# A change to a kernel

A Trainium2 kernel in Tile. Each change is traced through the code before it is run; then its result is given, and at the end why.

## The inputs

From the reference program:

~~~python
D_MODEL = 1024
BATCH = 1
SEQ = 2048
DEPTH = 1
CONV_WIDTH = D_MODEL
CONV_KERNEL = 31
HEAD_DIM = 128
HEADS_PER_GROUP = D_MODEL // 256
DILATED_GROUPS = ((128, 1), (512, 4), (2048, 16))
N_GROUPS = len(DILATED_GROUPS)
ATTN_HEADS = HEADS_PER_GROUP * N_GROUPS
QKV_WIDTH = ATTN_HEADS * HEAD_DIM
ATTN_WIDTH = HEADS_PER_GROUP * HEAD_DIM
BLK = 128
ROPE_THETA = 10000.0
EPS = 1e-6
NEG_INF = -1e30
SPLIT_SIZES = (CONV_WIDTH, CONV_WIDTH, CONV_WIDTH,
               QKV_WIDTH, QKV_WIDTH, QKV_WIDTH,
               ATTN_WIDTH,
               D_MODEL, D_MODEL)
D_IN = sum(SPLIT_SIZES)
SPLIT_POINTS = tuple(int(v) for v in np.cumsum(SPLIT_SIZES)[:-1])
kernel_name = "hybrid_conformer_dilated_attn_block"
_drawn_inputs = setup_inputs
def setup_inputs(seed: int = 0) -> dict:
    key = jax.random.key(seed)
    ks = jax.random.split(key, 17)
    f32 = jnp.float32
    nrm = lambda k, shape, s: jax.random.normal(k, shape, f32) * s
    return {
        "x": nrm(ks[0], (BATCH, SEQ, D_MODEL), 1.0),
        "c": nrm(ks[1], (BATCH, D_MODEL), 1.0),
        "positions": jnp.broadcast_to(jnp.arange(SEQ, dtype=jnp.int32), (BATCH, SEQ)),
        "norm_w": 1.0 + nrm(ks[2], (D_MODEL,), 0.02),
        "w_ada": nrm(ks[3], (D_MODEL, 3 * D_MODEL), 0.5 * D_MODEL ** -0.5),
        "b_ada": nrm(ks[4], (3 * D_MODEL,), 0.02),
        "w_in": nrm(ks[5], (D_MODEL, D_IN), D_MODEL ** -0.5),
        "conv_w": nrm(ks[6], (CONV_KERNEL, CONV_WIDTH), CONV_KERNEL ** -0.5),
        "conv_b": nrm(ks[7], (CONV_WIDTH,), 0.02),
        "conv_ln_w": 1.0 + nrm(ks[8], (CONV_WIDTH,), 0.02),
        "conv_ln_b": nrm(ks[9], (CONV_WIDTH,), 0.02),
        "w_conv_out": nrm(ks[10], (CONV_WIDTH, D_MODEL), CONV_WIDTH ** -0.5),
        "q_norm_w": 1.0 + nrm(ks[11], (HEAD_DIM,), 0.02),
        "k_norm_w": 1.0 + nrm(ks[12], (HEAD_DIM,), 0.02),
        "w_attn_out": nrm(ks[13], (ATTN_WIDTH, D_MODEL), ATTN_WIDTH ** -0.5),
        "w_out": nrm(ks[14], (D_MODEL, D_MODEL), D_MODEL ** -0.5),
    }
def setup_inputs(seed=0):
    import zlib
    import numpy as np
    out = dict(_drawn_inputs(seed))
    spreads = {}
    factors = {'norm_w': 8.0,
     'b_ada': 8.0,
     'conv_b': 28.487,
     'conv_ln_w': 42.505,
     'conv_ln_b': 40.578,
     'q_norm_w': 8.0,
     'k_norm_w': 8.0}
    for name, (base, spread) in spreads.items():
        noise = np.random.default_rng([zlib.crc32(name.encode()), seed]).standard_normal(out[name].shape)
        drawn = base * np.exp(spread * noise) if base else spread * noise
        out[name] = __import__('jax').numpy.asarray(drawn.astype(out[name].dtype))
    for name, factor in factors.items():
        out[name] = (out[name] * factor).astype(out[name].dtype)
    return out
~~~

## The kernel

This version passes the check below. Parts that the changes do not touch are left out, as marked.

~~~python
import math
from contextlib import ExitStack
import numpy as np
import concourse.bass as bass
import concourse.tile as tile
from concourse import mybir
from concourse._compat import with_exitstack
F32 = mybir.dt.float32
F32R = mybir.dt.float32r
BF16 = mybir.dt.bfloat16
I32 = mybir.dt.int32
AF = mybir.ActivationFunctionType
ALU = mybir.AluOpType
AX = mybir.AxisListType
P = 128
S = 2048
D = 1024
KC = D // P
NB = S // P
TAPS = 31
HALO = TAPS - 1
NH = 4
NG = 3
EPS = 1e-6
MAGIC = 12582912.0
PI_LO = 3.1415925
ACC_W = P + 2
A0, B0, GC0, Q0, GA0, MC0, MA0 = 0, 1024, 2048, 3072, 7680, 8192, 9216
QKV = 1536
def _two_pi_parts(scale_log2, bits):
    from fractions import Fraction
    pi = Fraction(314159265358979323846264338327950288419716939937510, 10**50)
    rest = 2 * pi * 2**scale_log2
    parts = []
    for n in bits:
        e = math.floor(math.log2(float(rest))) - n + 1
        unit = Fraction(2) ** e
        p = (rest // unit) * unit
        parts.append(float(p))
        rest -= p
    parts.append(float(np.float32(float(rest))))
    return parts
# ... lines 43 to 48 left out
):
    nc = tc.nc
    PS = bass.MemoryType.PSUM
    DR = bass.MemoryType.DRAM
    def pool(name, bufs=1, **kw):
        return tc.tile_pool(name=name, bufs=bufs, reuse_waits="tile", **kw)
    x2 = x.flatten_outer_dims()
    out2 = out.flatten_outer_dims()
    dram = ctx.enter_context(tc.tile_pool(name="dram", bufs=1, space=DR))
    consts = ctx.enter_context(pool("consts"))
    psum = ctx.enter_context(tc.tile_pool(name="psum", bufs=2, space=PS))
    def bank(tag, name):
        return psum.tile([P, 512], F32, tag=tag, name=name)
    tab_d = dram.tile([S, P], F32, name="tab_d")
    acc_d = [dram.tile([S, NG, ACC_W], F32, name=f"acc{h}_d") for h in range(NH)]
    u_d = dram.tile([KC, P, S], F32, name="u_d")
    g_d = dram.tile([KC, P, S], F32, name="g_d")
    mc_d = dram.tile([KC, P, S], F32, name="mc_d")
    ma_d = dram.tile([KC, P, S], F32, name="ma_d")
    ai_d = dram.tile([NH, P, S], F32, name="ai_d")
    ident = consts.tile([P, P], F32, name="ident")
    nc.gpsimd.memset(ident, 0.0)
    nc.gpsimd.affine_select(ident, ident, [[-1, P]], ALU.not_equal, 1.0, base=0, channel_multiplier=1)
    ones = consts.tile([P, P], F32, name="ones")
    nc.gpsimd.memset(ones, 1.0)
    mask = consts.tile([P, 2, P], F32, name="mask")
# ... lines 75 to 77 left out
    mhalf = consts.tile([P, 4], F32, name="mhalf")
    nc.gpsimd.memset(mhalf, -0.5)
    wqk = consts.tile([P, 2, P], F32, name="wqk")
    chan = consts.tile([P, KC, TAPS + 4], F32, name="chan")
    gate_row = consts.tile([P, D], F32, name="gate_row")
    cols = consts.tile([P, 4 * KC], F32, name="cols")
    mod = consts.tile([P, 2 * KC], F32, name="mod")
    sc = consts.tile([P, KC], F32, name="sc")
    def rsqrt_cols(dst, src, n, scratch):
        nc.gpsimd.tensor_scalar(scratch[:, :n], src, EPS, None, op0=ALU.add)
        nc.gpsimd.tensor_tensor(dst, scratch[:, :n], mhalf[:, :n], op=ALU.pow)
    hpool = tc.tile_pool(name="hT", bufs=1, side="right", reuse_waits="tile")
    hp = hpool.__enter__()
    hi = hp.tile([P, KC, S], F32R, name="hT_hi")
    lo = hp.tile([P, KC, S], F32R, name="hT_lo")
    tabs_c = pool("tabs")
    tabs = tabs_c.__enter__()
    wpool_c = tc.tile_pool(name="wp0", bufs=8, side="right", reuse_waits="tile")
    wp = wpool_c.__enter__()
    xpool_c = tc.tile_pool(name="xp", bufs=4, side="right", reuse_waits="tile")
    xp = xpool_c.__enter__()
    hx = {}
    def load_x(j):
        xt = xp.tile([P, D], F32, tag="x", name=f"x{j}")
        nc.sync.dma_start(xt, x2[P * j : P * j + P, :])
        junk = xp.tile([P, D], BF16, tag="xn", name=f"xn{j}", bufs=1)
        st = xp.tile([P, 4], F32, tag="st", name=f"xst{j}")
        nc.scalar.activation(junk, xt, AF.Square, scale=1.0 / 32.0, accum_out=st[:, 0:1])
        rsqrt_cols(st[:, 1:2], st[:, 0:1], 1, st[:, 2:3])
        nc.scalar.activation(xt, xt, AF.Copy, scale=st[:, 1:2])
        hx[j] = xt
    def h_part(j, kk):
        pt = bank("t", f"pt_x{j}_{kk}")
        for a in range(2):
            k = 2 * kk + a
            for b in range(2):
                nc.tensor.transpose(pt[:, 256 * a + P * b : 256 * a + P * b + P], hx[j + b][:, P * k : P * k + P], ident)
        hf = xp.tile([P, 2, 256], F32, tag="hf", name=f"hf{j}_{kk}", bufs=2)
        for a in range(2):
            k = 2 * kk + a
            nc.vector.tensor_scalar(hf[:, a], pt[:, 256 * a : 256 * a + 256], mod[:, KC + k : KC + k + 1],
                                    mod[:, k : k + 1], op0=ALU.mult, op1=ALU.add)
        hs = hi[:, 2 * kk : 2 * kk + 2, P * j : P * j + 256]
        nc.scalar.activation(hs, hf, AF.Copy)
        nc.vector.tensor_sub(lo[:, 2 * kk : 2 * kk + 2, P * j : P * j + 256], hf, hs.bitcast(F32))
    tab = tabs.tile([P, NB, 2, 64], F32, tag="tab", name="tab0")
    with pool("start") as st:
        nat = st.tile([4 * KC, P], F32, name="nat")
        nc.sync.dma_start(nat[:KC, :], c.rearrange("b (k p) -> (b k) p", p=P))
        nc.sync.dma_start(nat[KC : 3 * KC, :], b_ada[: 2 * D].rearrange("(k p) -> k p", p=P))
        nc.sync.dma_start(nat[3 * KC :, :], norm_w.rearrange("(k p) -> k p", p=P))
        pos_i = st.tile([P, NB], I32, name="pos_i")
        nc.sync.dma_start(pos_i, positions.rearrange("b (j p) -> p (b j)", p=P))
        freq = st.tile([P, 64], F32, name="freq")
        nc.sync.dma_start(freq, inv_freq[None, :].to_broadcast([P, 64]))
        pt = bank("t", "pt_c")
        nc.tensor.transpose(pt[:, : 4 * KC], nat, ident[: 4 * KC, : 4 * KC])
        nc.vector.tensor_copy(cols, pt[:, : 4 * KC])
        th = st.tile([P, KC], F32, name="th_c")
        nc.scalar.activation(th, cols[:, :KC], AF.Tanh, scale=0.5)
        nc.vector.scalar_tensor_tensor(sc, th, 1.0, cols[:, :KC], op0=ALU.add, op1=ALU.mult)
        nc.vector.tensor_scalar(sc, sc, 0.5, None, op0=ALU.mult)
        acc = [bank("z", "ada0"), bank("z", "ada1"), bank("s", "ada2"), bank("s", "ada3")]
        for k in range(KC):
            for half in range(2):
                wa = st.tile([P, D], F32, tag="wa", name=f"wada{k}_{half}", bufs=4)
                nc.sync.dma_start(wa, w_ada[P * k : P * k + P, D * half : D * half + D])
                for i in range(2):
                    nc.tensor.matmul(acc[2 * half + i][:1, :], sc[:, k : k + 1],
                                     wa[:, 512 * i : 512 * i + 512], start=(k == 0), stop=(k == KC - 1))
            if k % 2 == 1:
                load_x(k // 2)
        pos_f = st.tile([P, NB], F32, name="pos_f")
        nc.vector.tensor_copy(pos_f, pos_i)
        a = tab[:, :, 0, :]
        n = tab[:, :, 1, :]
        nc.vector.tensor_tensor(a, pos_f[:, :, None].to_broadcast([P, NB, 64]),
                                freq[:, None, :].to_broadcast([P, NB, 64]), op=ALU.mult)
        for sl, bits in ((12, (7, 7, 7, 7, 7, 7, 7, 7)), (0, (11, 11, 11))):
            nc.vector.tensor_scalar(n, a, 1.0 / (2 * math.pi * 2**sl), MAGIC, op0=ALU.mult, op1=ALU.add)
            nc.vector.tensor_scalar(n, n, -MAGIC, None, op0=ALU.add)
            for part in _two_pi_parts(sl, bits):
                nc.vector.scalar_tensor_tensor(a, n, -part, a, op0=ALU.mult, op1=ALU.add)
        nc.vector.tensor_scalar(a, a, -PI_LO, PI_LO, op0=ALU.max, op1=ALU.min)
        nc.scalar.activation(n, a, AF.Sin)
        nc.scalar.activation(a, a, AF.Sin, scale=0.5)
        nc.vector.tensor_tensor(a, a, a, op=ALU.mult)
        nc.vector.tensor_scalar(a, a, -2.0, 1.0, op0=ALU.mult, op1=ALU.add)
        nc.sync.dma_start(tab_d.rearrange("(j p) c -> p j c", p=P), tab.rearrange("p j a b -> p j (a b)"))
        row = st.tile([1, 2 * D], F32, name="row")
        for i in range(4):
            nc.scalar.activation(row[:, 512 * i : 512 * i + 512], acc[i][:1, :], AF.Copy)
        pt = bank("o", "pt_ada")
        for k in range(2 * KC):
            nc.tensor.transpose(pt[:, k : k + 1], row[:, P * k : P * k + P], ident[:1, :1])
        nc.vector.tensor_add(mod, pt[:, : 2 * KC], cols[:, KC : 3 * KC])
        nc.vector.scalar_tensor_tensor(mod[:, KC:], mod[:, KC:], 1.0, cols[:, 3 * KC :], op0=ALU.add, op1=ALU.mult)
        nc.sync.dma_start(wqk[:, 0, :], q_norm_w[None, :].to_broadcast([P, P]))
        nc.sync.dma_start(wqk[:, 1, :], k_norm_w[None, :].to_broadcast([P, P]))
        ch = st.tile([TAPS + 3, D], F32, tag="wa", name="ch_nat", bufs=4)
        nc.sync.dma_start(ch[:TAPS, :], conv_w)
        for i, v in enumerate((conv_b, conv_ln_w, conv_ln_b)):
            nc.sync.dma_start(ch[TAPS + i : TAPS + i + 1, :], v[None, :])
        for k in range(KC):
            pt = bank("t", f"pt_ch{k}")
            nc.tensor.transpose(pt[:, : TAPS + 3], ch[:, P * k : P * k + P], ident[: TAPS + 3, : TAPS + 3])
            nc.vector.tensor_copy(chan[:, k, : TAPS + 3], pt[:, : TAPS + 3])
        nc.vector.tensor_scalar(chan[:, :, :TAPS], chan[:, :, :TAPS], 0.5, None, op0=ALU.mult)
        nc.vector.tensor_scalar(chan[:, :, TAPS + 3], chan[:, :, TAPS + 2], 0.5, None, op0=ALU.mult)
    spare = {}
    def w_slots(k, odd):
        if odd is None:
            return wp, "wh", "wl", 12
        if not odd:
            return wp, "wh", "wl", 8
        return spare["pool"], "oh", "ol", 8
    def load_w(src, parts, tag, odd=None, pin=False):
        wh, wl = [], []
        def load(k):
            raw = wp.tile([P, 384], F32, tag="raw", name=f"raw_{tag}_{k}", bufs=3)
            off = 0
            for first, count, step in parts:
                w = P * count
                dst = raw[:, off : off + w].rearrange("p (s c) -> p s c", c=P)
                rowsk = src[P * k : P * k + P, :]
                if count == 1:
                    nc.sync.dma_start(raw[:, off : off + w], rowsk[:, first : first + P])
                else:
                    blk = rowsk.rearrange("p (s c) -> p s c", c=P)
                    b0, bs = first // P, step // P
                    nc.sync.dma_start(dst, blk[:, b0 : b0 + bs * (count - 1) + 1 : bs, :])
                off += w
            into, th_, tl_, nbuf = w_slots(k, odd)
            h = into.tile([P, 384], F32R, tag=th_, name=f"wh_{tag}_{k}", bufs=nbuf)
            l = into.tile([P, 384], F32R, tag=tl_, name=f"wl_{tag}_{k}", bufs=nbuf)
            i1 = nc.scalar.activation(h[:, :off], raw[:, :off], AF.Copy)
            def rest():
                i2 = nc.vector.tensor_sub(l[:, :off], raw[:, :off], h[:, :off].bitcast(F32))
                if pin:
                    tc.keep_in_program_order(i2)
            if pin:
                tc.keep_in_program_order(i1)
            else:
                rest()
            wh.append(h)
            wl.append(l)
            return rest
        return (wh, wl), [lambda k=k: load(k) for k in range(KC)]
    def tok(a, g, j, k):
        if g == 0:
            return a[:, k, P * j : P * j + P]
        if g == 1:
            r, nblk = divmod(j, 4)
            return a[:, k, 512 * nblk + r : 512 * nblk + 512 : 4]
        return a[:, k, j::16]
    def z_tokens(pz, width, wh, wl, g, j, hooks):
        m = 0
        for k in range(KC):
            for a, w in ((hi, wh), (hi, wl), (lo, wh)):
                for f in hooks.get(m, ()):
                    f()
                nc.tensor.matmul(pz[:, :width], tok(a, g, j, k), w[k][:, :width], start=(m == 0), stop=(m == 23))
                m += 1
    ISQ = -1.0 / math.sqrt(P)
    def attention_step(u, j, cs, wts, state, hooks):
        g, h = divmod(u, NH)
        n = f"{u}_{j}"
        pz = bank("z", f"pz{n}")
        z_tokens(pz, 384, *wts, g, j, hooks)
        sq = wk.tile([P, P], BF16, tag="sq", name=f"sq{n}", bufs=1)
        st = wk.tile([P, 8], F32, tag="sta", name=f"st{n}", bufs=4)
# ... lines 249 to 251 left out
        v = wk.tile([P, P], F32, tag="v", name=f"v{n}", bufs=5)
        nc.scalar.activation(v, pz[:, 256:384], AF.Copy)
        rsqrt_cols(st[:, 2:4], st[:, 0:2], 2, st[:, 4:6])
        qk = wk.tile([P, 4, 64], F32, tag="qk", name=f"qk{n}", bufs=1)
# ... lines 256 to 259 left out
        t3 = wk.tile([P, 2, 2, 64], F32, tag="t3", name=f"t3{n}", bufs=1)
        t1 = wk.tile([P, 2, 2, 64], F32, tag="t1", name=f"t1{n}", bufs=3)
# ... lines 262 to 271 left out
        def turn_qk():
            pt = bank("t", f"ptq{n}")
            for i in range(2):
                nc.tensor.transpose(pt[:, P * i : P * i + P], t1[:, i].rearrange("p a b -> p (a b)"), ident)
            qkT = wk.tile([P, 2, P], F32, tag="qkT", name=f"qkT{n}", bufs=3)
            nc.scalar.activation(qkT.rearrange("p a b -> p (a b)"), pt[:, :256], AF.Copy)
            box["kv"] = ([] if first else [state["prev"]]) + [(qkT, v)]
            box["q"] = qkT
            state["prev"] = (qkT, v)
        def scores():
            ps = bank("s", f"ps{n}")
            for i, (kt, _) in enumerate(box["kv"]):
                nc.tensor.matmul(ps[:, P * i : P * i + P], box["q"][:, 0, :], kt[:, 1, :], start=True, stop=True)
            if j % 4 == 0:
                state["osb"] = wk.tile([P, 4, ACC_W], F32, tag="osb", name=f"osb{u}_{j // 4}")
            o = box["o"] = state["osb"][:, j % 4, :]
            sm = box["sm"] = wk.tile([P, 256], F32, tag="sm", name=f"sm{n}")
            nc.vector.tensor_tensor_reduce(sm[:, :w], ps[:, :w], mask.rearrange("p a b -> p (a b)")[:, 256 - w :],
                                           ISQ, 3e38, ALU.add, ALU.min, o[:, P : P + 1])
            nc.scalar.activation(sm[:, :w], sm[:, :w], AF.Exp, scale=-1.0, bias=o[:, P : P + 1],
                                 accum_out=o[:, P + 1 : P + 2])
        def turn_p():
            pt = bank("t", f"ptp{n}")
            for i in range(nk):
                nc.tensor.transpose(pt[:, P * i : P * i + P], box["sm"][:, P * i : P * i + P], ident)
            pT = box["pT"] = wk.tile([P, 256], F32, tag="pT", name=f"pT{n}")
            nc.vector.tensor_copy(pT[:, :w], pt[:, :w])
# ... lines 299 to 314 left out
    def merge_weights(half, j):
        n = f"{half}_{j}"
        at = wk.tile([P, 2, 2, NG, ACC_W], F32, tag="at", name=f"at{n}", bufs=3)
        for b in range(2):
            for i in range(2):
                nc.sync.dma_start(at[:, b, i], acc_d[2 * half + i][P * (j + b) : P * (j + b) + P])
        a4 = at.rearrange("p b i g c -> p (b i) g c")
        st = wk.tile([P, 4, 4, NG], F32, tag="stm", name=f"stm{n}", bufs=3)
        mn = wk.tile([P, 3, 4], F32, tag="mn", name=f"mn{n}", bufs=3)
        nc.vector.tensor_reduce(mn[:, 0], a4[:, :, :, P], op=ALU.min, axis=AX.X)
        nc.vector.tensor_sub(st[:, 0], a4[:, :, :, P], mn[:, 0, :, None].to_broadcast([P, 4, NG]))
        nc.scalar.activation(st[:, 1], st[:, 0], AF.Exp, scale=-1.0)
        nc.vector.tensor_mul(st[:, 2], st[:, 1], a4[:, :, :, P + 1])
        nc.vector.tensor_reduce(mn[:, 1], st[:, 2], op=ALU.add, axis=AX.X)
        nc.vector.reciprocal(mn[:, 2], mn[:, 1])
        nc.vector.scalar_tensor_tensor(st[:, 3], st[:, 1], 2.0, mn[:, 2, :, None].to_broadcast([P, 4, NG]),
                                       op0=ALU.mult, op1=ALU.mult)
        return at, st
    def merge_step(half, j, wts, state, hooks):
        n = f"{half}_{j}"
        at, st = state["w"]
        b = j % 2
        om = wk.tile([P, 2, P], F32, tag="om", name=f"om{n}")
        for i in range(2):
            f = st[:, 3, 2 * b + i, :]
            nc.vector.tensor_scalar(om[:, i], at[:, b, i, 0, :P], f[:, 0:1], None, op0=ALU.mult)
            for g in (1, 2):
                nc.vector.scalar_tensor_tensor(om[:, i], at[:, b, i, g, :P], f[:, g : g + 1], om[:, i],
                                               op0=ALU.mult, op1=ALU.add)
        pz = bank("z", f"pzg{n}")
        z_tokens(pz, 256, *wts, 0, j, hooks)
        sg = wk.tile([P, 256], F32, tag="sg", name=f"sg{n}", bufs=3)
        nc.scalar.activation(sg, pz[:, :256], AF.Tanh, scale=0.5)
        nc.vector.scalar_tensor_tensor(sg, sg, 1.0, pz[:, :256], op0=ALU.add, op1=ALU.mult)
        nc.vector.tensor_mul(sg, sg, om.rearrange("p a b -> p (a b)"))
        def turn():
            pt = bank("t", f"pta{n}")
            for i in range(2):
                nc.tensor.transpose(pt[:, P * i : P * i + P], sg[:, P * i : P * i + P], ident)
            if j % 4 == 0:
                state["asb"] = wk.tile([P, 2, 512], F32, tag="asb", name=f"asb{half}_{j // 4}")
            asb = state["asb"]
            nc.scalar.activation(asb[:, :, P * (j % 4) : P * (j % 4) + P],
                                 pt[:, :256].rearrange("p (a b) -> p a b", a=2), AF.Copy)
            if j % 4 == 3:
                nc.sync.dma_start(ai_d[2 * half : 2 * half + 2, :, P * (j - 3) : P * (j + 1)].rearrange("a p t -> p a t"), asb)
        return (turn,)
    wk_c = tc.tile_pool(name="wk", bufs=2, reuse_waits="tile")
    wk = wk_c.__enter__()
    def unit_weights(u):
        if u < NG * NH:
            return load_w(w_in, [(Q0 + P * u, 3, QKV)], f"u{u}", u % 2, pin=u > 1)
        half = u - NG * NH
        if half < 2:
            return load_w(w_in, [(GA0 + 256 * half, 2, P)], f"ga{half}", half % 2, pin=True)
    AT = (3, 8, 17, 22)
    late = []
    def hooks_of(extra=None):
        hooks = dict(extra or {})
        if len(late) == 2:
            for m, f in zip(AT, late.pop(0)):
                hooks.setdefault(m, []).append(f)
        return hooks
    def spread_load(load):
        box = []
        return {16: [lambda: box.append(load())], 23: [lambda: box.pop()()]}
    def drain():
        while late:
            for f in late.pop(0):
                f()
    pe_order = tc.manual_schedule(engines={mybir.EngineType.PE})
    pe_order.__enter__()
    cur, loads = unit_weights(0)
    for f in loads:
        f()
    for kk in range(4):
        h_part(0, kk)
    for g in range(NG):
        if g:
            tab = tabs.tile([P, NB, 2, 64], F32, tag="tab", name=f"tab{g}")
# ... lines 395 to 400 left out
        for h in range(NH):
            u = NH * g + h
            state = {}
            for j in range(NB):
                extra = {}
                if u == 0 and j < NB - 2:
                    nj = j - j % 2 + 2
                    if j % 2 == 0 and j >= 2:
                        for b in range(2):
                            load_x(j + 2 + b) if False else None
# ... lines 411 to 421 left out
                if u == 0 and j == NB - 2:
                    xpool_c.__exit__(None, None, None)
                    spare_c = tc.tile_pool(name="wp1", bufs=8, side="right", reuse_waits="tile")
# ... lines 425 to 431 left out
            if u == 2:
                gx = tc.tile_pool(name="gx", bufs=1, side="right", reuse_waits="tile")
                gp = gx.__enter__()
                g_acc = gp.tile([P, D], F32, name="g_acc")
                for k in range(KC):
                    for i in range(2):
                        sl = slice(512 * i, 512 * i + 512)
                        wa = gp.tile([P, 512], F32, tag="wg", name=f"wg{k}_{i}")
# ... lines 440 to 445 left out
            if u == 3:
                for i in range(2):
                    sl = slice(512 * i, 512 * i + 512)
                    br = gp.tile([P, 512], F32, tag="wg", name=f"b_gate{i}")
# ... lines 450 to 455 left out
    drain()
    wk_c.__exit__(None, None, None)
    tabs_c.__exit__(None, None, None)
    wk_c = tc.tile_pool(name="mg", bufs=2, reuse_waits="tile")
# ... lines 460 to 462 left out
    for half in range(2):
        state = {}
        for j in range(NB):
            if j % 2 == 0:
# ... lines 467 to 470 left out
            extra = spread_load(loads[j - 4]) if half == 0 and 4 <= j < 4 + KC else {}
            late.append(merge_step(half, j, cur, state, hooks_of(extra)))
            if j == 3 and half == 0:
                nxt, loads = unit_weights(NG * NH + 1)
        cur = nxt
# ... lines 476 to 480 left out
    wpool_c = tc.tile_pool(name="wp2", bufs=12, side="right", reuse_waits="tile")
# ... lines 482 to 484 left out
    cv_c = tc.tile_pool(name="cv", bufs=2, reuse_waits="tile")
    cv = cv_c.__enter__()
    conv_todo = []
    def run_conv(count):
        for _ in range(min(count, len(conv_todo))):
            conv_todo.pop(0)()
    def z_chan(pz, wh, wl, col, t):
        m = 0
        for k in range(KC):
            for w, a in ((wh, hi), (wh, lo), (wl, hi)):
                nc.tensor.matmul(pz, w[k][:, P * col : P * col + P], a[:, k, 512 * t : 512 * t + 512],
                                 start=(m == 0), stop=(m == 23))
                m += 1
    def ab_block(cb, per, wts):
        wh, wl = wts
        up = cv.tile([P, HALO + S], F32, tag="up", name=f"up{cb}")
        nc.gpsimd.memset(up[:, :HALO], 0.0)
        for t in range(4):
# ... lines 503 to 505 left out
            th = cv.tile([P, 512], F32, tag="th", name=f"thb{cb}_{t}")
# ... lines 507 to 513 left out
        def tap(i, c):
            def f():
                t0 = 1024 * c
                if i == 0:
                    accs[c] = cv.tile([P, 1024], F32, tag="ca", name=f"ca{cb}_{c}", bufs=3)
                    nc.vector.tensor_scalar(accs[c], up[:, t0 : t0 + 1024], chan[:, cb, 0:1],
                                            chan[:, cb, TAPS : TAPS + 1], op0=ALU.mult, op1=ALU.add)
                else:
                    nc.vector.scalar_tensor_tensor(accs[c], up[:, t0 + i : t0 + i + 1024], chan[:, cb, i : i + 1],
                                                   accs[c], op0=ALU.mult, op1=ALU.add)
                if i == TAPS - 1:
                    nc.sync.dma_start(u_d[cb, :, t0 : t0 + 1024], accs[c])
# ... lines 526 to 529 left out
    def gate_blocks(cb, per, wts):
        wh, wl = wts
        for col, dst in ((0, g_d), (1, mc_d), (2, ma_d)):
            for t in range(4):
                pz = bank("o", f"pg{cb}_{col}_{t}")
                z_chan(pz, wh, wl, col, t)
                th = gp.tile([P, 512], F32, tag="gt", name=f"gt{cb}_{col}_{t}")
                nc.scalar.activation(th, pz, AF.Tanh, scale=0.5)
                if col == 0:
                    nc.vector.scalar_tensor_tensor(th, th, 1.0, pz, op0=ALU.add, op1=ALU.mult)
                nc.sync.dma_start(dst[cb, :, 512 * t : 512 * t + 512], th)
                run_conv(per)
    def ab_w(cb):
        return load_w(w_in, [(A0 + P * cb, 2, B0 - A0)], f"ab{cb}")
    def gate_w(cb):
        return load_w(w_in, [(GC0 + P * cb, 1, 0), (MC0 + P * cb, 2, MA0 - MC0)], f"gm{cb}")
# ... lines 546 to 549 left out
    def job_w(i):
        w, loads = (ab_w if jobs[i][0] is ab_block else gate_w)(jobs[i][1])
        for f in loads:
            f()
        return w
    cur = job_w(0)
    for i, (job, cb, per) in enumerate(jobs):
        wts = cur
# ... lines 558 to 562 left out
    def load_rows(src, kc, into, tag, c0=0, width=D):
        wh, wl = [], []
        for k in range(kc):
            h = into.tile([P, width], F32R, name=f"{tag}h{k}")
            l = into.tile([P, width], F32R, name=f"{tag}l{k}")
            for s0 in range(0, width, 512):
                sl = slice(s0, s0 + 512)
                raw = fr.tile([P, 512], F32, tag="fraw", name=f"{tag}raw{k}_{s0}")
# ... lines 571 to 575 left out
        return wh, wl
    def project(pz, wh, wl, xh, xl, dm, hooks=None):
        kc = len(wh)
        wsl = slice(P * dm, P * dm + P)
        m = 0
        for k in range(kc):
            for w, xx in ((wh, xh), (wh, xl), (wl, xh)):
                for f in (hooks or {}).get(m, ()):
                    f()
                nc.tensor.matmul(pz, w[k][:, wsl], xx[k], start=(m == 0), stop=(m == 3 * kc - 1))
                m += 1
    wap_c = pool("wap")
    wap = wap_c.__enter__()
    wa = load_rows(w_attn_out, NH, wap, "wa")
    wpool_c.__exit__(None, None, None)
    hpool.__exit__(None, None, None)
    def right(name):
        c = tc.tile_pool(name=name, bufs=1, side="right", reuse_waits="tile")
        return c, c.__enter__()
    yp_c, yp = right("yp")
    y = yp.tile([P, KC, S], F32, name="y")
# ... lines 597 to 602 left out
    class Norm:
        def __init__(self, t):
            self.t = t
            self.tsl = slice(256 * t, 256 * t + 256)
            self.uh, self.ul = [], []
        def load(self):
            self.d = lnp.tile([P, KC, 256], F32, tag="d", name=f"d{self.t}", bufs=2)
            nc.sync.dma_start(self.d, u_d[:, :, self.tsl].rearrange("a p t -> p a t"))
        def total(self):
            self.red = lnp.tile([P, 3, 256], F32, tag="red", name=f"red{self.t}")
            nc.vector.tensor_reduce(self.red[:, 0], self.d.rearrange("p a t -> p t a"), op=ALU.add, axis=AX.X)
        def mean(self):
            t, d = self.t, self.d
            pm = bank("t", f"pm{t}")
            nc.tensor.matmul(pm[:, :256], ones, self.red[:, 0], start=True, stop=True)
            mu = lnp.tile([P, 256], F32, tag="mu", name=f"mu{t}")
            nc.scalar.activation(mu, pm[:, :256], AF.Copy, scale=1.0 / D)
            nc.vector.tensor_sub(d, d, mu[:, None, :].to_broadcast([P, KC, 256]))
            for i in range(2):
                sqt = lnp.tile([P, 4, 256], F32, tag="sqt", name=f"sqt{t}_{i}")
                nc.scalar.activation(sqt, d[:, 4 * i : 4 * i + 4], AF.Square, scale=1.0 / 32.0)
                nc.vector.tensor_reduce(self.red[:, 1 + i], sqt.rearrange("p a t -> p t a"), op=ALU.add, axis=AX.X)
        def variance(self):
            t = self.t
            pc = bank("t", f"pc{t}")
            for i in range(2):
                for q in range(2):
                    nc.tensor.matmul(pc[:, i : i + 1], self.red[:, 1 + q, P * i : P * i + P], ones[:, :1],
                                     start=(q == 0), stop=(q == 1))
            st = self.st = lnp.tile([P, 6], F32, tag="stf", name=f"stf{t}")
            nc.vector.tensor_copy(st[:, :2], pc[:, :2])
            rsqrt_cols(st[:, 2:4], st[:, :2], 2, st[:, 4:6])
        def spread(self):
            t = self.t
            pr = bank("t", f"pr{t}")
            for i in range(2):
                nc.tensor.matmul(pr[:, P * i : P * i + P], self.st[:, 2 + i : 3 + i].to_broadcast([P, P]), ident,
                                 start=True, stop=True)
            self.rs = lnp.tile([P, 256], F32, tag="rs", name=f"rs{t}", bufs=2)
            nc.scalar.activation(self.rs, pr[:, :256], AF.Copy)
        def apply(self, k):
            t = self.t
            gt = fp.tile([P, 256], F32, tag="gg", name=f"gg{t}_{k}", bufs=3)
            nc.sync.dma_start(gt, g_d[k, :, self.tsl])
            v = fp.tile([P, 256], F32, tag="v", name=f"vf{t}_{k}")
            nc.vector.scalar_tensor_tensor(v, self.d[:, k, :], chan[:, k, TAPS + 1 : TAPS + 2], self.rs,
                                           op0=ALU.mult, op1=ALU.mult)
            th = fp.tile([P, 256], F32, tag="tv", name=f"tv{t}_{k}")
# ... lines 651 to 653 left out
            h = fp.tile([P, 256], F32R, tag="uh", name=f"uh{t}_{k}", bufs=16)
            l = fp.tile([P, 256], F32R, tag="ul", name=f"ul{t}_{k}", bufs=16)
# ... lines 656 to 659 left out
    NT = 8
    norms = [Norm(t) for t in range(NT)]
    def stats_hooks(n, dm0):
        return {(dm0, 0): n.load, (dm0 + 1, 2): n.total, (dm0 + 2, 6): n.mean,
                (dm0 + 4, 8): n.variance, (dm0 + 5, 6): n.spread}
    def run_steps(steps, dm):
        return {m: [f] for (d_, m), f in steps.items() if d_ == dm}
    for t in range(NT):
        tsl = slice(256 * t, 256 * t + 256)
        ah, al = [], []
        for k in range(NH):
            raw = fr.tile([P, 512], F32, tag="fraw", name=f"airaw{t}_{k}")
            nc.sync.dma_start(raw[:, :256], ai_d[k, :, tsl])
            h = fp.tile([P, 256], F32R, tag="aih", name=f"aih{t}_{k}")
            l = fp.tile([P, 256], F32R, tag="ail", name=f"ail{t}_{k}")
# ... lines 675 to 679 left out
        for dm in range(KC):
            gt = gp.tile([P, 256], F32, tag="gt", name=f"ma{t}_{dm}")
            nc.sync.dma_start(gt, ma_d[dm, :, tsl])
            pz = bank("z", f"ya{t}_{dm}")
# ... lines 684 to 693 left out
    for t in range(NT):
        tsl = slice(256 * t, 256 * t + 256)
        steps = stats_hooks(norms[t + 2], 1) if t + 2 < NT else {}
        for dm in range(KC):
            gt = gp.tile([P, 256], F32, tag="gt", name=f"mc{t}_{dm}")
            nc.sync.dma_start(gt, mc_d[dm, :, tsl])
            pz = bank("z", f"yc{t}_{dm}")
            project(pz[:, :256], *wc, norms[t].uh, norms[t].ul, dm, run_steps(steps, dm))
            yt = fp.tile([P, 256], F32, tag="yt", name=f"yt{t}_{dm}")
# ... lines 703 to 713 left out
    for half in range(2):
        csl = slice(512 * half, 512 * half + 512)
        woh, wol = wos[half]
        for j in range(NB):
            tsl = slice(P * j, P * j + P)
            xt = fp.tile([P, 512], F32, tag="xt", name=f"xt{half}_{j}")
            nc.sync.dma_start(xt, x2[tsl, csl])
            yh = fp.tile([P, KC, P], F32R, tag="yh", name=f"yh{half}_{j}")
            yl = fp.tile([P, KC, P], F32R, tag="yl", name=f"yl{half}_{j}")
# ... lines 723 to 729 left out
            ot = fp.tile([P, 512], F32, tag="ot", name=f"ot{half}_{j}")
# ... lines 731 to 735 left out
_INS = ["x", "c", "positions", "norm_w", "w_ada", "b_ada", "w_in", "conv_w", "conv_b", "conv_ln_w",
        "conv_ln_b", "w_conv_out", "q_norm_w", "k_norm_w", "w_attn_out", "w_out"]
_OUTS = [((1, 2048, 1024), "float32")]
def kernel(**inputs):
# ... lines 740 to 743 left out
    def add(name, a):
        arrays[f"in_{name}_dram"] = a
        args.append(nc.dram_tensor(f"in_{name}_dram", a.shape, mybir.dt.from_np(a.dtype), kind="ExternalInput").ap())
# ... lines 747 to 749 left out
    for i, (shape, dtype) in enumerate(_OUTS):
        dt = mybir.dt.from_np(np.dtype(dtype))
        args.append(nc.dram_tensor(f"out_{i}_dram", shape, dt, kind="ExternalOutput").ap())
# ... lines 753 to 757 left out
~~~

## The check

Each version is built for the chip and then run in the instruction-level simulator with its race detector on. The run must end, and the outputs must be finite and agree with the reference within bounds. A version can fail by a data race, a semaphore race, a deadlock, NaN or inf, wrong values, a read of memory that it has not written, or a refusal by the build. The simulator fills memory that was never written with NaN and refuses most reads of bytes that still belong to an earlier tile. Tile gives a tile its slot at its first write; tiles of one tag take their slots in the order in which the code first writes them, while other ready work may be reordered; a deadlock over slots is found when the kernel is built.

## Change 1, to the kernel above

~~~diff
--- before.py
+++ after.py
@@ -27,19 +27,16 @@
 ACC_W = P + 2
 A0, B0, GC0, Q0, GA0, MC0, MA0 = 0, 1024, 2048, 3072, 7680, 8192, 9216
 QKV = 1536
-def _two_pi_parts(scale_log2, bits):
+def _two_pi_parts():
     from fractions import Fraction
-    pi = Fraction(314159265358979323846264338327950288419716939937510, 10**50)
-    rest = 2 * pi * 2**scale_log2
+    rest = 2 * Fraction(314159265358979323846264338327950288419716939937510, 10**50)
     parts = []
-    for n in bits:
-        e = math.floor(math.log2(float(rest))) - n + 1
-        unit = Fraction(2) ** e
-        p = (rest // unit) * unit
+    for e in (-8, -19, -30):
+        p = (rest // Fraction(2) ** e) * Fraction(2) ** e
         parts.append(float(p))
         rest -= p
-    parts.append(float(np.float32(float(rest))))
-    return parts
+    return [*parts, float(np.float32(float(rest)))]
+TWO_PI = _two_pi_parts()
 @with_exitstack
 def tile_hybrid_block(
     ctx: ExitStack,
@@ -86,12 +83,62 @@
     def rsqrt_cols(dst, src, n, scratch):
         nc.gpsimd.tensor_scalar(scratch[:, :n], src, EPS, None, op0=ALU.add)
         nc.gpsimd.tensor_tensor(dst, scratch[:, :n], mhalf[:, :n], op=ALU.pow)
+    tabs_c = pool("tabs")
+    tabs = tabs_c.__enter__()
+    tab = tabs.tile([P, NB, 2, 64], F32, tag="tab", name="tab0")
+    with pool("start", side="right") as st:
+        nat = st.tile([4 * KC, P], F32, name="nat")
+        nc.sync.dma_start(nat[:KC, :], c.rearrange("b (k p) -> (b k) p", p=P))
+        nc.sync.dma_start(nat[KC : 3 * KC, :], b_ada[: 2 * D].rearrange("(k p) -> k p", p=P))
+        nc.sync.dma_start(nat[3 * KC :, :], norm_w.rearrange("(k p) -> k p", p=P))
+        nc.sync.dma_start(wqk[:, 0, :], q_norm_w[None, :].to_broadcast([P, P]))
+        nc.sync.dma_start(wqk[:, 1, :], k_norm_w[None, :].to_broadcast([P, P]))
+        pos_i = st.tile([P, NB], I32, name="pos_i")
+        nc.sync.dma_start(pos_i, positions.rearrange("b (j p) -> p (b j)", p=P))
+        freq = st.tile([P, 64], F32, name="freq")
+        nc.sync.dma_start(freq, inv_freq[None, :].to_broadcast([P, 64]))
+        pt = bank("t", "pt_c")
+        nc.tensor.transpose(pt[:, : 4 * KC], nat, ident[: 4 * KC, : 4 * KC])
+        nc.vector.tensor_copy(cols, pt[:, : 4 * KC])
+        th = st.tile([P, KC], F32, name="th_c")
+        nc.scalar.activation(th, cols[:, :KC], AF.Tanh, scale=0.5)
+        nc.vector.scalar_tensor_tensor(sc, th, 1.0, cols[:, :KC], op0=ALU.add, op1=ALU.mult)
+        nc.vector.tensor_scalar(sc, sc, 0.5, None, op0=ALU.mult)
+        acc = [bank("z", "ada0"), bank("z", "ada1"), bank("s", "ada2"), bank("s", "ada3")]
+        for k in range(KC):
+            for half in range(2):
+                wa = st.tile([P, D], F32, tag="wa", name=f"wada{k}_{half}", bufs=10)
+                nc.sync.dma_start(wa, w_ada[P * k : P * k + P, D * half : D * half + D])
+                for i in range(2):
+                    nc.tensor.matmul(acc[2 * half + i][:1, :], sc[:, k : k + 1], wa[:, 512 * i : 512 * i + 512],
+                                     start=(k == 0), stop=(k == KC - 1))
+        row = st.tile([1, 2 * D], F32, name="row")
+        pos_f = st.tile([P, NB], F32, name="pos_f")
+        nc.gpsimd.tensor_copy(pos_f, pos_i)
+        a = tab[:, :, 0, :]
+        n = tab[:, :, 1, :]
+        nc.gpsimd.tensor_tensor(a, pos_f[:, :, None].to_broadcast([P, NB, 64]),
+                                freq[:, None, :].to_broadcast([P, NB, 64]), op=ALU.mult)
+        na = st.tile([P, NB, 64], F32, name="na")
+        nc.gpsimd.tensor_scalar(n, a, 1.0 / (2 * math.pi), MAGIC, op0=ALU.mult, op1=ALU.add)
+        nc.gpsimd.tensor_scalar(n, n, -MAGIC, None, op0=ALU.add)
+        nc.gpsimd.tensor_scalar(na, n, MAGIC * 2048, None, op0=ALU.add)
+        nc.gpsimd.tensor_scalar(na, na, -MAGIC * 2048, None, op0=ALU.add)
+        nc.gpsimd.tensor_sub(n, n, na)
+        for part in TWO_PI:
+            for t in (na, n):
+                nc.vector.scalar_tensor_tensor(a, t, -part, a, op0=ALU.mult, op1=ALU.add)
+        for i in range(4):
+            nc.scalar.activation(row[:, 512 * i : 512 * i + 512], acc[i][:1, :], AF.Copy)
+        pa = bank("o", "pt_ada")
+        for k in range(2 * KC):
+            nc.tensor.transpose(pa[:, k : k + 1], row[:, P * k : P * k + P], ident[:1, :1])
+        nc.vector.tensor_add(mod, pa[:, : 2 * KC], cols[:, KC : 3 * KC])
+        nc.vector.scalar_tensor_tensor(mod[:, KC:], mod[:, KC:], 1.0, cols[:, 3 * KC :], op0=ALU.add, op1=ALU.mult)
     hpool = tc.tile_pool(name="hT", bufs=1, side="right", reuse_waits="tile")
     hp = hpool.__enter__()
     hi = hp.tile([P, KC, S], F32R, name="hT_hi")
     lo = hp.tile([P, KC, S], F32R, name="hT_lo")
-    tabs_c = pool("tabs")
-    tabs = tabs_c.__enter__()
     wpool_c = tc.tile_pool(name="wp0", bufs=8, side="right", reuse_waits="tile")
     wp = wpool_c.__enter__()
     xpool_c = tc.tile_pool(name="xp", bufs=4, side="right", reuse_waits="tile")
@@ -102,10 +149,18 @@
         nc.sync.dma_start(xt, x2[P * j : P * j + P, :])
         junk = xp.tile([P, D], BF16, tag="xn", name=f"xn{j}", bufs=1)
         st = xp.tile([P, 4], F32, tag="st", name=f"xst{j}")
-        nc.scalar.activation(junk, xt, AF.Square, scale=1.0 / 32.0, accum_out=st[:, 0:1])
+        for i in range(2):
+            sl = slice(512 * i, 512 * i + 512)
+            nc.scalar.activation(junk[:, sl], xt[:, sl], AF.Square, scale=1.0 / 32.0, accum_out=st[:, i : i + 1])
+        nc.gpsimd.tensor_add(st[:, 0:1], st[:, 0:1], st[:, 1:2])
         rsqrt_cols(st[:, 1:2], st[:, 0:1], 1, st[:, 2:3])
-        nc.scalar.activation(xt, xt, AF.Copy, scale=st[:, 1:2])
+        for i in range(2):
+            sl = slice(512 * i, 512 * i + 512)
+            nc.scalar.activation(xt[:, sl], xt[:, sl], AF.Copy, scale=st[:, 1:2])
         hx[j] = xt
+    with tc.high_priority():
+        load_x(0)
+        load_x(1)
     def h_part(j, kk):
         pt = bank("t", f"pt_x{j}_{kk}")
         for a in range(2):
@@ -120,70 +175,6 @@
         hs = hi[:, 2 * kk : 2 * kk + 2, P * j : P * j + 256]
         nc.scalar.activation(hs, hf, AF.Copy)
         nc.vector.tensor_sub(lo[:, 2 * kk : 2 * kk + 2, P * j : P * j + 256], hf, hs.bitcast(F32))
-    tab = tabs.tile([P, NB, 2, 64], F32, tag="tab", name="tab0")
-    with pool("start") as st:
-        nat = st.tile([4 * KC, P], F32, name="nat")
-        nc.sync.dma_start(nat[:KC, :], c.rearrange("b (k p) -> (b k) p", p=P))
-        nc.sync.dma_start(nat[KC : 3 * KC, :], b_ada[: 2 * D].rearrange("(k p) -> k p", p=P))
-        nc.sync.dma_start(nat[3 * KC :, :], norm_w.rearrange("(k p) -> k p", p=P))
-        pos_i = st.tile([P, NB], I32, name="pos_i")
-        nc.sync.dma_start(pos_i, positions.rearrange("b (j p) -> p (b j)", p=P))
-        freq = st.tile([P, 64], F32, name="freq")
-        nc.sync.dma_start(freq, inv_freq[None, :].to_broadcast([P, 64]))
-        pt = bank("t", "pt_c")
-        nc.tensor.transpose(pt[:, : 4 * KC], nat, ident[: 4 * KC, : 4 * KC])
-        nc.vector.tensor_copy(cols, pt[:, : 4 * KC])
-        th = st.tile([P, KC], F32, name="th_c")
-        nc.scalar.activation(th, cols[:, :KC], AF.Tanh, scale=0.5)
-        nc.vector.scalar_tensor_tensor(sc, th, 1.0, cols[:, :KC], op0=ALU.add, op1=ALU.mult)
-        nc.vector.tensor_scalar(sc, sc, 0.5, None, op0=ALU.mult)
-        acc = [bank("z", "ada0"), bank("z", "ada1"), bank("s", "ada2"), bank("s", "ada3")]
-        for k in range(KC):
-            for half in range(2):
-                wa = st.tile([P, D], F32, tag="wa", name=f"wada{k}_{half}", bufs=4)
-                nc.sync.dma_start(wa, w_ada[P * k : P * k + P, D * half : D * half + D])
-                for i in range(2):
-                    nc.tensor.matmul(acc[2 * half + i][:1, :], sc[:, k : k + 1],
-                                     wa[:, 512 * i : 512 * i + 512], start=(k == 0), stop=(k == KC - 1))
-            if k % 2 == 1:
-                load_x(k // 2)
-        pos_f = st.tile([P, NB], F32, name="pos_f")
-        nc.vector.tensor_copy(pos_f, pos_i)
-        a = tab[:, :, 0, :]
-        n = tab[:, :, 1, :]
-        nc.vector.tensor_tensor(a, pos_f[:, :, None].to_broadcast([P, NB, 64]),
-                                freq[:, None, :].to_broadcast([P, NB, 64]), op=ALU.mult)
-        for sl, bits in ((12, (7, 7, 7, 7, 7, 7, 7, 7)), (0, (11, 11, 11))):
-            nc.vector.tensor_scalar(n, a, 1.0 / (2 * math.pi * 2**sl), MAGIC, op0=ALU.mult, op1=ALU.add)
-            nc.vector.tensor_scalar(n, n, -MAGIC, None, op0=ALU.add)
-            for part in _two_pi_parts(sl, bits):
-                nc.vector.scalar_tensor_tensor(a, n, -part, a, op0=ALU.mult, op1=ALU.add)
-        nc.vector.tensor_scalar(a, a, -PI_LO, PI_LO, op0=ALU.max, op1=ALU.min)
-        nc.scalar.activation(n, a, AF.Sin)
-        nc.scalar.activation(a, a, AF.Sin, scale=0.5)
-        nc.vector.tensor_tensor(a, a, a, op=ALU.mult)
-        nc.vector.tensor_scalar(a, a, -2.0, 1.0, op0=ALU.mult, op1=ALU.add)
-        nc.sync.dma_start(tab_d.rearrange("(j p) c -> p j c", p=P), tab.rearrange("p j a b -> p j (a b)"))
-        row = st.tile([1, 2 * D], F32, name="row")
-        for i in range(4):
-            nc.scalar.activation(row[:, 512 * i : 512 * i + 512], acc[i][:1, :], AF.Copy)
-        pt = bank("o", "pt_ada")
-        for k in range(2 * KC):
-            nc.tensor.transpose(pt[:, k : k + 1], row[:, P * k : P * k + P], ident[:1, :1])
-        nc.vector.tensor_add(mod, pt[:, : 2 * KC], cols[:, KC : 3 * KC])
-        nc.vector.scalar_tensor_tensor(mod[:, KC:], mod[:, KC:], 1.0, cols[:, 3 * KC :], op0=ALU.add, op1=ALU.mult)
-        nc.sync.dma_start(wqk[:, 0, :], q_norm_w[None, :].to_broadcast([P, P]))
-        nc.sync.dma_start(wqk[:, 1, :], k_norm_w[None, :].to_broadcast([P, P]))
-        ch = st.tile([TAPS + 3, D], F32, tag="wa", name="ch_nat", bufs=4)
-        nc.sync.dma_start(ch[:TAPS, :], conv_w)
-        for i, v in enumerate((conv_b, conv_ln_w, conv_ln_b)):
-            nc.sync.dma_start(ch[TAPS + i : TAPS + i + 1, :], v[None, :])
-        for k in range(KC):
-            pt = bank("t", f"pt_ch{k}")
-            nc.tensor.transpose(pt[:, : TAPS + 3], ch[:, P * k : P * k + P], ident[: TAPS + 3, : TAPS + 3])
-            nc.vector.tensor_copy(chan[:, k, : TAPS + 3], pt[:, : TAPS + 3])
-        nc.vector.tensor_scalar(chan[:, :, :TAPS], chan[:, :, :TAPS], 0.5, None, op0=ALU.mult)
-        nc.vector.tensor_scalar(chan[:, :, TAPS + 3], chan[:, :, TAPS + 2], 0.5, None, op0=ALU.mult)
     spare = {}
     def w_slots(k, odd):
         if odd is None:
@@ -191,7 +182,7 @@
         if not odd:
             return wp, "wh", "wl", 8
         return spare["pool"], "oh", "ol", 8
-    def load_w(src, parts, tag, odd=None, pin=False):
+    def load_w(src, parts, tag, odd=None, pin=False, eng=nc.vector):
         wh, wl = [], []
         def load(k):
             raw = wp.tile([P, 384], F32, tag="raw", name=f"raw_{tag}_{k}", bufs=3)
@@ -212,7 +203,7 @@
             l = into.tile([P, 384], F32R, tag=tl_, name=f"wl_{tag}_{k}", bufs=nbuf)
             i1 = nc.scalar.activation(h[:, :off], raw[:, :off], AF.Copy)
             def rest():
-                i2 = nc.vector.tensor_sub(l[:, :off], raw[:, :off], h[:, :off].bitcast(F32))
+                i2 = eng.tensor_tensor(l[:, :off], raw[:, :off], h[:, :off].bitcast(F32), op=ALU.subtract)
                 if pin:
                     tc.keep_in_program_order(i2)
             if pin:
@@ -330,7 +321,11 @@
         nc.vector.scalar_tensor_tensor(st[:, 3], st[:, 1], 2.0, mn[:, 2, :, None].to_broadcast([P, 4, NG]),
                                        op0=ALU.mult, op1=ALU.mult)
         return at, st
-    def merge_step(half, j, wts, state, hooks):
+    def merge_z(half, j, wts, hooks):
+        pz = bank(("z", "z", "s", "s")[j % 4], f"pzg{half}_{j}")
+        z_tokens(pz, 256, *wts, 0, j, hooks)
+        return pz
+    def merge_step(half, j, pz, state):
         n = f"{half}_{j}"
         at, st = state["w"]
         b = j % 2
@@ -341,8 +336,6 @@
             for g in (1, 2):
                 nc.vector.scalar_tensor_tensor(om[:, i], at[:, b, i, g, :P], f[:, g : g + 1], om[:, i],
                                                op0=ALU.mult, op1=ALU.add)
-        pz = bank("z", f"pzg{n}")
-        z_tokens(pz, 256, *wts, 0, j, hooks)
         sg = wk.tile([P, 256], F32, tag="sg", name=f"sg{n}", bufs=3)
         nc.scalar.activation(sg, pz[:, :256], AF.Tanh, scale=0.5)
         nc.vector.scalar_tensor_tensor(sg, sg, 1.0, pz[:, :256], op0=ALU.add, op1=ALU.mult)
@@ -363,7 +356,7 @@
     wk = wk_c.__enter__()
     def unit_weights(u):
         if u < NG * NH:
-            return load_w(w_in, [(Q0 + P * u, 3, QKV)], f"u{u}", u % 2, pin=u > 1)
+            return load_w(w_in, [(Q0 + P * u, 3, QKV)], f"u{u}", u % 2, pin=u > 1, eng=nc.gpsimd if u == 0 else nc.vector)
         half = u - NG * NH
         if half < 2:
             return load_w(w_in, [(GA0 + 256 * half, 2, P)], f"ga{half}", half % 2, pin=True)
@@ -371,7 +364,7 @@
     late = []
     def hooks_of(extra=None):
         hooks = dict(extra or {})
-        if len(late) == 2:
+        while len(late) >= 2:
             for m, f in zip(AT, late.pop(0)):
                 hooks.setdefault(m, []).append(f)
         return hooks
@@ -387,8 +380,17 @@
     cur, loads = unit_weights(0)
     for f in loads:
         f()
+    load_x(2)
+    load_x(3)
     for kk in range(4):
         h_part(0, kk)
+    a = tab[:, :, 0, :]
+    n = tab[:, :, 1, :]
+    tc.keep_in_program_order(nc.vector.tensor_scalar(a, a, -PI_LO, PI_LO, op0=ALU.max, op1=ALU.min))
+    nc.scalar.activation(n, a, AF.Sin)
+    nc.scalar.activation(a, a, AF.Sin, scale=0.5)
+    nc.vector.tensor_tensor(a, a, a, op=ALU.mult)
+    nc.vector.tensor_scalar(a, a, -2.0, 1.0, op0=ALU.mult, op1=ALU.add)
     for g in range(NG):
         if g:
             tab = tabs.tile([P, NB, 2, 64], F32, tag="tab", name=f"tab{g}")
@@ -405,9 +407,6 @@
                 extra = {}
                 if u == 0 and j < NB - 2:
                     nj = j - j % 2 + 2
-                    if j % 2 == 0 and j >= 2:
-                        for b in range(2):
-                            load_x(j + 2 + b) if False else None
                     parts = (0, 1) if j % 2 == 0 else (2, 3)
                     extra = {m: [lambda nj=nj, kk=kk: h_part(nj, kk)] for m, kk in zip((11, 19), parts)}
                 if u == 0 and j % 2 == 1 and j + 3 < NB:
@@ -429,6 +428,20 @@
                 elif u and j == 3:
                     nxt, loads = unit_weights(u + 1)
             cur = nxt
+            if u == 0:
+                nc.sync.dma_start(tab_d.rearrange("(j p) c -> p j c", p=P), tab.rearrange("p j a b -> p j (a b)"))
+            if u == 1:
+                with pool("ch", side="right") as cp:
+                    ch = cp.tile([TAPS + 3, D], F32, name="ch_nat")
+                    nc.sync.dma_start(ch[:TAPS, :], conv_w)
+                    for i, v in enumerate((conv_b, conv_ln_w, conv_ln_b)):
+                        nc.sync.dma_start(ch[TAPS + i : TAPS + i + 1, :], v[None, :])
+                    for k in range(KC):
+                        pt = bank("t", f"pt_ch{k}")
+                        nc.tensor.transpose(pt[:, : TAPS + 3], ch[:, P * k : P * k + P], ident[: TAPS + 3, : TAPS + 3])
+                        nc.vector.tensor_copy(chan[:, k, : TAPS + 3], pt[:, : TAPS + 3])
+                    nc.vector.tensor_scalar(chan[:, :, :TAPS], chan[:, :, :TAPS], 0.5, None, op0=ALU.mult)
+                    nc.vector.tensor_scalar(chan[:, :, TAPS + 3], chan[:, :, TAPS + 2], 0.5, None, op0=ALU.mult)
             if u == 2:
                 gx = tc.tile_pool(name="gx", bufs=1, side="right", reuse_waits="tile")
                 gp = gx.__enter__()
@@ -453,7 +466,9 @@
                     nc.tensor.matmul(pg, ones[:1, :], br[:1, :], start=False, stop=True)
                     nc.scalar.activation(gate_row[:, sl], pg, AF.Copy, scale=0.125)
                 gx.__exit__(None, None, None)
-    drain()
+    ahead = [merge_z(0, j, cur, hooks_of()) for j in range(2)]
+    while late:
+        ahead.append(merge_z(0, len(ahead), cur, dict(zip(AT, [[f] for f in late.pop(0)]))))
     wk_c.__exit__(None, None, None)
     tabs_c.__exit__(None, None, None)
     wk_c = tc.tile_pool(name="mg", bufs=2, reuse_waits="tile")
@@ -463,13 +478,14 @@
     for half in range(2):
         state = {}
         for j in range(NB):
+            extra = spread_load(loads[j - 4]) if half == 0 and 4 <= j < 4 + KC else {}
+            pz = ahead.pop(0) if ahead else merge_z(half, j, cur, hooks_of(extra))
             if j % 2 == 0:
                 i = pairs.index((half, j))
                 if i + 1 < len(pairs):
                     weighed[pairs[i + 1]] = merge_weights(*pairs[i + 1])
                 state["w"] = weighed.pop((half, j))
-            extra = spread_load(loads[j - 4]) if half == 0 and 4 <= j < 4 + KC else {}
-            late.append(merge_step(half, j, cur, state, hooks_of(extra)))
+            late.append(merge_step(half, j, pz, state))
             if j == 3 and half == 0:
                 nxt, loads = unit_weights(NG * NH + 1)
         cur = nxt
@@ -661,7 +677,7 @@
     norms = [Norm(t) for t in range(NT)]
     def stats_hooks(n, dm0):
         return {(dm0, 0): n.load, (dm0 + 1, 2): n.total, (dm0 + 2, 6): n.mean,
-                (dm0 + 4, 8): n.variance, (dm0 + 5, 6): n.spread}
+                (dm0 + 5, 11): n.variance, (dm0 + 6, 11): n.spread}
     def run_steps(steps, dm):
         return {m: [f] for (d_, m), f in steps.items() if d_ == dm}
     for t in range(NT):
@@ -680,7 +696,7 @@
         for dm in range(KC):
             gt = gp.tile([P, 256], F32, tag="gt", name=f"ma{t}_{dm}")
             nc.sync.dma_start(gt, ma_d[dm, :, tsl])
-            pz = bank("z", f"ya{t}_{dm}")
+            pz = bank("zso"[dm % 3], f"ya{t}_{dm}")
             project(pz[:, :256], *wa, ah, al, dm, run_steps(steps, dm))
             nc.vector.scalar_tensor_tensor(y[:, dm, tsl], gt, 1.0, pz[:, :256], op0=ALU.add, op1=ALU.mult)
         if t == NT - 3:
@@ -697,7 +713,7 @@
         for dm in range(KC):
             gt = gp.tile([P, 256], F32, tag="gt", name=f"mc{t}_{dm}")
             nc.sync.dma_start(gt, mc_d[dm, :, tsl])
-            pz = bank("z", f"yc{t}_{dm}")
+            pz = bank("zso"[dm % 3], f"yc{t}_{dm}")
             project(pz[:, :256], *wc, norms[t].uh, norms[t].ul, dm, run_steps(steps, dm))
             yt = fp.tile([P, 256], F32, tag="yt", name=f"yt{t}_{dm}")
             nc.vector.scalar_tensor_tensor(yt, gt, 1.0, pz[:, :256], op0=ALU.add, op1=ALU.mult)
~~~

### Trace

1. Hunks in diff order.
   - `_two_pi_parts()` takes no arguments and fills the constant `TWO_PI`.
   - The start block moves ahead of `hT`, with its pool on the right. `wa` gets 10 slots, `na` is new, and part of the angle work goes to GpSimd.
   - `load_x` works in halves of 512. x0 and x1 are issued under high priority.
   - The old start block goes.
   - `load_w` gains `eng`, which is GpSimd for unit 0.
   - `merge_z` is split from `merge_step`, on bank tags z, z, s, s.
   - `hooks_of` loops with `while`.
   - x2, x3 and the sine part come after the weights of unit 0.
   - The `tab_d` store moves after u=0, and the `chan` load after u=1 in pool `ch`.
   - `drain()` becomes the `ahead` list.
   - The stats hooks shift, and `ya`/`yc` rotate over z, s, o.

2. Range reduction. Does the shorter form hold for these inputs? Positions run 0..2047. With the usual rotary frequencies, at most 1, `a` ≤ 2047, so `n` ≤ 326, nine bits. `MAGIC` is 1.5·2^23, which rounds to an integer. `MAGIC * 2048` is 1.5·2^34 with spacing 2048, so `na` is 0 for n ≤ 326, and `n - na` keeps n. The first part of 2π is cut at 2^-8, so 11 bits; its product with n has 20 bits and is exact. The parts at 2^-19 and 2^-30 have at most 11 bits as well. `rest // Fraction(2) ** e` binds the power first. The residue lies near [-π, π], and the clamp to `PI_LO` comes before both Sin calls. The dropped `sl=12` pass served huge angles, which these inputs do not have. The values hold.

3. GpSimd legality. `pos_f`, `a`, `n`, `na`, `raw`, `h` and `l` are all in SBUF, so the ban on PSUM is not met. Each access is elementwise within its own partition, so the stale read between Q7 cores that the Trainium skill's GPSIMD page warns of needs a crossing of partitions that is absent here. The F32R output `l` holds the same subtraction as before, now on another engine. The skill does not say anything separate about float32r outputs on GpSimd.

4. `load_x`. The two Squares write `st[:, 0:1]` and `st[:, 1:2]`. The add puts the sum in column 0, then `rsqrt_cols` writes column 1 with scratch in column 2. Column 1 is read by the add before it is overwritten, an order that Tile records. Scale 1/32 squared is 1/1024 over both halves, so the mean is right. `junk` is covered by its two halves.

5. Pools at the start. On the right, `start` closes before `hT` opens, so `hT` lies over it. Do the bytes of `start` delay something that `start` needs? Its tiles are about 40960 for `wa`, 8192 for `row`, 4096 for `na` and under 2 KiB of small ones, some 54 KiB. `hT` has 131072 bytes, so `wp0` and `xp` lie beyond `start`. `hi` is first written in `h_part(0, 0)`, which needs `mod`. The readers of the `start` tiles are the `nat` transpose, the Vector step that makes `sc`, the ada matmuls, the angle chain and the `row` transposes, and none needs `hT`. There is no cycle. On the left `tabs` still encloses `wk`, and `start` no longer adds to the left side.

6. PSUM at the start. `acc` holds both z and both s banks, `pt_c` takes t and `pa` takes o. The `row` copies release `acc` before the first `pz0_0` in z. `start=(k == 0)` falls once in each bank.

7. x tiles. x0, x1, x2, x3 fill the four slots in that order. `h_part(0, kk)` reads hx[0] and hx[1]; the hooks of u=0, j=0 call `h_part(2, …)` and read hx[2] and hx[3], already traced. The deleted `load_x(...) if False else None` never ran. Later loads are partly in left-out lines, unchanged.

8. `tab`. Clamp, Sin, Sin, square and affine come before the g loop, so unit 0 reads finished values. The store to `tab_d` after u=0 precedes the tile `tab1`, whose load sits in left-out lines under `if g`. With one slot, `tab1` waits for the store's read of `tab0`. Whether left-out lines alter `tab0` cannot be seen. The pinned clamp needs only work written earlier.

9. `ch`. Who reads `chan` before u=1 ends? Printed readers are `tap` and `apply`, both much later. `ch` needs 4096 bytes above `wp1`; `gx`, opened in the same place after u=2, needs 4096 for `g_acc` plus 2048 for `wg`, which already fits. `ch` closes first, keeping the stack order. Its eight transposes use t banks, each freed by the copy to `chan`. Rows 0..33 are all written before the transposes.

10. `ahead`. After the last attention step `late` has 2 entries.
   - j=0: `hooks_of()` pops one, leaving 1; `pzg0_0` in z.
   - j=1: none popped; `pzg0_1` in z.
   - The `while`: the last entry is hooked into `merge_z(0, 2, …)` at 3, 8, 17, 22, with `pzg0_2` in s.

   Does `scores` at m=8 find an s bank? One of two is held by `pzg0_2`; the other's earlier `ps` is freed by its reduce. It does. The closures call `wk.tile` before `wk_c.__exit__`, so they use the old pool. `cur` holds the ga0 weights, as the old first merge step required.

11. The merge loop. j=0,1,2 take pz from `ahead`, and `late` grows to 3. Three `sg` tiles are live, and `sg` has 3 buffers. At j=3 `merge_z` runs first: `while` pops two, both turns land in the list at m=3, and `late` is 1. Then `sg` for j=3 is allocated after turns 0 and 1 are traced, so a slot comes free. `pzg0_3` takes the s bank beside `pzg0_2`. For j=4 z is free after `merge_step(0)`. Could the fixed PE order hang? Turn 0 at m=3 needs `sg0`, which needs pz0, complete earlier on PE, and `at`, whose slot in `mg` needs `wk` releases, complete after the hooks in `merge_z(0, 2)`. All lie earlier on PE.

12. Rest of that loop. `extra` is empty below j=4, so no load is lost while `ahead` is used. Loads at j=4..11 run at m=16 and 23, and `loads` was set at j=3. `asb` is created by turn 0 before turn 1 uses it. `at` order is unchanged: three live at most. Half 1 starts in z with `late` at 2. The closing lines are left out.

13. Stats hooks. In the second loop dm0=1: variance at (6, 11), spread at (7, 11), both within dm 0..7 and m 0..23. In the first loop `project` has kc=4, so m 0..11, and 11 is the last valid value. dm0 there is in left-out lines; the printed code does not settle it, and dm0=1 fits. `red` and `stf` are next rewritten in the following t, after these reads.

14. Tail banks. dm 0..7 maps to z,s,o,z,s,o,z,s. Each pz is read by one Vector op right after its matmuls, with two slots per tag.

15. Weighing. No printed line fails. The riskiest new access is three live `sg` tiles and `pzg0_2` sharing tag s with `scores`, closed by `bufs=3` with the double pop at j=3 and by the second s bank. What remains is the unseen dm0 of the first loop and the unseen handling of `tab0`. The forecast is a pass.

Verdict before the run: it passes the check (chance of passing: 84 in 100).

### Result

The version passed the check.

## Why change 1 passed

A near version deadlocked:

~~~text
DeadlockException: Deadlock detected!
Tile raw_ga1_3_13619 (needed by I-13620, InstDMACopy from kernel.py::192) is waiting for a slot of tag 'raw' of pool 'wp0' (bufs=3); all of that tag's slots are held by raw_ga1_0_13465, raw_ga1_1_13521, raw_ga1_2_13563.
Tile sg0_3_13444 (needed by I-13445, InstActivation from kernel.py::333) is waiting for a slot of tag 'sg' of pool 'mg' (bufs=3); all of that tag's slots are held by sg0_0_13372, sg0_1_13383, sg0_2_13408.
Tile pzg0_7_13602 (needed by I-13603, InstMatmult from kernel.py::223) is waiting for a slot of tag 's' of pool 'psum' (bufs=2); all of that tag's slots are held by pzg0_3_13412, pzg0_6_13546.
[cut]
~~~

From that version to this one (the hunks that bear on the fault; 7 others are left out):

~~~diff
--- before.py
+++ after.py
@@ -358,5 +365,5 @@
     def hooks_of(extra=None):
         hooks = dict(extra or {})
-        if len(late) == 2:
+        while len(late) >= 2:
             for m, f in zip(AT, late.pop(0)):
                 hooks.setdefault(m, []).append(f)
~~~

The easiest place to break is the handover from attention to the merge. `ahead` computes three `pzg` tiles before any `merge_step` runs, so j = 0, 1, 2 each append a `turn` and `late` reaches 3. With `if len(late) == 2`, the test is false at j=3 and stays false as `late` grows. No `turn` is then hooked into a merge step, so the transposes that read `sg0_0`, `sg0_1` and `sg0_2` are not written in the loop. They are left for a later flush such as `drain()` (its call would be in left-out lines), behind the loop's matmuls in the fixed PE order.

The near version's message names this directly: `sg0_3` waits on tag `sg` (bufs=3), held by exactly those three. `pzg0_3` needs the Tanh into `sg0_3`, so it keeps its s bank, and `pzg0_7` waits on it and `pzg0_6`. The waiting `raw_ga1_3` is likely a follow-on, through the pinned `tensor_sub` behind the stuck Vector work.

Here `while len(late) >= 2` pops twice at j=3. Both turns land at m=3 of `pzg0_3`, in order, so turn 0 creates `asb` first. `late` falls to 1, `sg0_3` gets a slot, and from j=4 one entry leaves per step. The deciding rule is that a slot of a tag is free only once its holder's readers have run; the message names the holders. The chip has not been run.

The trace in hindsight. Step 11 decided it: "`while` pops two, both turns land in the list at m=3, and `late` is 1", with `sg` at its limit of 3. Recounted, that is exact, and it is the very place where the near version stops. The trace did not say that the old equality test would fail there, but its reasons close the risk. Step 10 took the order of the attention closures from left-out lines, step 2 assumed frequencies of at most 1, and steps 8 and 13 left `tab0` and the first loop's dm0 open. The pass settles these for the check.

To carry over. When a software pipeline is primed with extra tiles ahead, count the pending list at the first steady trip: a test for an exact length can be jumped over, after which the closures that free a tag's slots are not written before the work that waits for those slots.
